# A change to a kernel

A Trainium2 kernel in Tile. Each change is traced through the code before it is run; then its result is given, and at the end why.

## The inputs

From the reference program:

~~~python
D_MODEL = 1024
BATCH = 1
SEQ = 512
DEPTH = 1
N_ATTN_HEADS = 8
SUB_HEAD_DIM = 64
V_HEAD_DIM = 2 * SUB_HEAD_DIM
ATTN_WIDTH = N_ATTN_HEADS * V_HEAD_DIM
ROPE_THETA = 10000.0
Q_BLOCK = 128
LAMBDA_BASE = 0.8
LAMBDA_AMP = 0.6
LAMBDA_RATE = 0.3
LRU_WIDTH = 1024
LRU_BLOCKS = 8
LRU_BLOCK_DIM = LRU_WIDTH // LRU_BLOCKS
CONV_WIDTH = 4
CONV_PAD_LEFT = (CONV_WIDTH - 1) // 2
CONV_PAD_RIGHT = CONV_WIDTH - 1 - CONV_PAD_LEFT
LRU_C = 8.0
N_DIRECTIONS = 2
N_GATED_BRANCHES = 2
PROJ_WIDTH = 3 * ATTN_WIDTH + 2 * LRU_WIDTH + N_GATED_BRANCHES * D_MODEL
SPLIT_POINTS = (ATTN_WIDTH, 2 * ATTN_WIDTH, 3 * ATTN_WIDTH,
                3 * ATTN_WIDTH + LRU_WIDTH, 3 * ATTN_WIDTH + 2 * LRU_WIDTH)
N_GROUPS = 4
EXPERTS_PER_GROUP = 4
N_EXPERTS = N_GROUPS * EXPERTS_PER_GROUP
TOP_K_IN_GROUP = 2
EXPERT_HIDDEN = 512
TOKEN_BLOCK = 128
RMS_EPS = 1e-6
kernel_name = "hybrid_diffattn_rglru_hmoe_encoder"
~~~

The reference program's inputs, by name, type and shape:

~~~text
x: float32 [1, 512, 1024]
norm1_gain: float32 [1, 1024]
w_in: float32 [1, 1024, 7168]
b_gates: float32 [1, 2048]
q_norm_gain: float32 [1, 64]
k_norm_gain: float32 [1, 64]
lambda_q1: float32 [1, 64]
lambda_k1: float32 [1, 64]
lambda_q2: float32 [1, 64]
lambda_k2: float32 [1, 64]
attn_subln_gain: float32 [1, 128]
w_attn_o: float32 [1, 1024, 1024]
conv_w: float32 [1, 4, 1024]
conv_b: float32 [1, 1024]
lru_wa: float32 [1, 2, 8, 128, 128]
lru_ba: float32 [1, 2, 1024]
lru_wi: float32 [1, 2, 8, 128, 128]
lru_bi: float32 [1, 2, 1024]
lru_lambda: float32 [1, 2, 1024]
w_lru_o: float32 [1, 1024, 1024]
w_out: float32 [1, 1024, 1024]
norm2_gain: float32 [1, 1024]
w_group_router: float32 [1, 1024, 4]
b_group_router: float32 [1, 4]
w_expert_router: float32 [1, 1024, 16]
b_expert_router: float32 [1, 16]
w_expert_gate: float32 [1, 16, 1024, 512]
w_expert_up: float32 [1, 16, 1024, 512]
w_expert_down: float32 [1, 16, 512, 1024]
~~~

## The kernel

This version passes the check below. Parts that the changes do not touch are left out, as marked.

~~~python
import math
from contextlib import ExitStack
import numpy as np
import concourse.bass as bass
import concourse.tile as tile
from concourse import bass_utils, mybir
from concourse._compat import with_exitstack
F32 = mybir.dt.float32
F32R = mybir.dt.float32r
BF16 = mybir.dt.bfloat16
U32 = mybir.dt.uint32
I32 = mybir.dt.int32
AF = mybir.ActivationFunctionType
ALU = mybir.AluOpType
AX = mybir.AxisListType
P = 128
D = 1024
S = 512
KD = D // P
NT = S // P
NH = 8
EPS = 1e-6
LAM_INIT = 0.8 - 0.6 * math.exp(-0.3 * 0)
N_EXP = 16
HID = 512
CAP = 104
NR = -(-S // CAP)
RAW = 3
GATES = ((4, 7), (), (4, 7), (1, 3, 5, 7))
RAW1 = 8
HOLD = 4
SOON = 2
EARLY = 1
P0 = 2
BEHIND = 29
FIRST = 3
HEAD = 18000
VALUES = 2500
LGATES = 13500
TURN = 1500
LOGITS = 1500
ROWS = S + P
PP = {}
_o = 0
for _n, _w in (("g1", 8), ("convw", 32), ("convb", 8), ("ba", 16), ("bi", 16), ("lam", 16),
               ("bg", 16), ("sub", 1), ("g2c", 8)):
    PP[_n] = (_o, _o + _w)
    _o += _w
NPP = _o
RW = {}
_o = 0
for _n, _w in (("qg", 64), ("kg", 64), ("lq1", 64), ("lk1", 64), ("lq2", 64), ("lk2", 64), ("g2", 1024), ("rb", 20)):
    RW[_n] = (_o, _o + _w)
    _o += _w
NRW = _o
CS = {}
_o = 0
for _n, _w in (("ident", P), ("tok", NT * 4), ("slot", 1), ("nslot", 1), ("beat", 32),
               ("cos", NT * 32), ("sin", NT * 32), ("tri", P), ("iota", P)):
    CS[_n] = (_o, _o + _w)
    _o += _w
NCS = _o
NCS0, NCS1 = CS["cos"][0], CS["tri"][0]
def _constants():
    c = np.zeros((P, NCS), np.float32)
    p = np.arange(P)
    def put(n, v):
        c[:, CS[n][0]:CS[n][1]] = np.asarray(v, np.float32).reshape(P, -1)
    put("ident", np.eye(P))
    put("tri", p[:, None] < p[None, :])
    put("iota", np.broadcast_to(p[None, :] + 1, (P, P)))
    pos = np.arange(S, dtype=np.float32)
    inv = np.float32(10000.0) ** (-np.arange(0, 64, 2, dtype=np.float32) / np.float32(64))
    ang = (pos[:, None] * inv[None, :].astype(np.float32)).astype(np.float32)
    put("cos", np.cos(ang).reshape(NT, P, 32).transpose(1, 0, 2))
    put("sin", np.sin(ang).reshape(NT, P, 32).transpose(1, 0, 2))
    tok = np.zeros((P, NT, 4))
    tok[:, :, 0] = 1.0
    tok[:, :, 1] = p[:, None]
    tok[:, :, 2] = P * np.arange(NT)[None, :]
    put("tok", tok)
    put("slot", S + p)
    put("nslot", -(S + p))
    i, j = np.arange(4)[:, None], np.arange(4)[None, :]
    put("beat", np.broadcast_to(np.concatenate([j < i, j > i], 1).reshape(1, 32), (P, 32)))
    return c
def _bc(ap, axis, n):
    a = ap.unsqueeze(axis)
    shape = list(a.shape)
    shape[axis] = n
    return a.broadcast_to(shape)
@with_exitstack
def hybrid_layer(ctx, tc, x, w_in, w_ao, w_lo, w_out, w_lg, w_rt, w_eg, w_eu, w_ed, pp, rw, cst, out):
    nc = tc.nc
    PE, ACT, DVE, POOL = nc.tensor, nc.scalar, nc.vector, nc.gpsimd
    mm = PE.matmul
    def f(ap):
        return ap.bitcast(F32)
    const = ctx.enter_context(tc.tile_pool(name="const", bufs=1))
    par = ctx.enter_context(tc.tile_pool(name="par", bufs=1))
    keep = ctx.enter_context(tc.tile_pool(name="keep", bufs=1))
    wraw = ctx.enter_context(tc.tile_pool(name="wraw", bufs=RAW))
    wspl = ctx.enter_context(tc.tile_pool(name="wspl", bufs=4))
    psp = ctx.enter_context(tc.tile_pool(name="psp", bufs=1, space=bass.MemoryType.PSUM))
    dram = ctx.enter_context(tc.tile_pool(name="dscr", bufs=1, space=bass.MemoryType.DRAM))
    def pj(name):
        return psp.tile([P, 512], F32, tag="J", name=name, bufs=2)
    def pss(name):
        return psp.tile([P, 512], F32, tag="S", name=name, bufs=3)
    def pm(name, dt=F32):
        return psp.tile([P, 512], dt, tag="M", name=name, bufs=3)
    C = const.tile([P, NCS0], F32, name="cst_sb")
    nc.gpsimd.dma_start(C, cst[:, 0:NCS0])
    PPt = const.tile([P, NPP], F32, name="pp_sb")
    nc.gpsimd.dma_start(PPt, pp)
    NRW1 = RW["g2"][0]
    n1 = tc.alloc_tile_pool(name="n1", bufs=1, side="right")
    R1 = n1.tile([P, NRW1], F32, name="rw_sb")
    nc.gpsimd.dma_start(R1, rw[0:1, 0:NRW1].broadcast_to([P, NRW1]))
    T1 = n1.tile([P, NCS1 - NCS0], F32, name="cst_tab")
    nc.gpsimd.dma_start(T1, cst[:, NCS0:NCS1])
    def cs(n):
        return C[:, CS[n][0]:CS[n][1]]
    def prm(n):
        return PPt[:, PP[n][0]:PP[n][1]]
    def row(n):
        return R1[:, RW[n][0]:RW[n][1]]
    places = {"rope": (keep, 1), "u0": (keep, 1), "u1": (keep, 1), "u2": (keep, 1), "raw": (wraw, RAW)}
    def unit(tag, shape, dt, name):
        pool, n = places[tag]
        return pool.tile(shape, dt, tag=tag, name=name, bufs=n)
    ident = cs("ident")
    mhalf = const.tile([P, 32], F32, name="mhalf")
    POOL.memset(mhalf, -0.5)
    def rpow(dst, src):
        n = src.free_size()
        return POOL.tensor_tensor(dst, src, mhalf[:, :n], op=ALU.pow)
    def split(dst_hi, dst_lo, src, eng=DVE):
        ACT.copy(dst_hi, src)
        eng.tensor_tensor(dst_lo, src, f(dst_hi), op=ALU.subtract)
    def load_split(src, name, behind=()):
        hs, ls_ = [], []
        for i in range(2):
            t = wraw.tile([P, 1024], F32, tag="raw", name=f"{name}_r{i}")
            nc.sync.dma_start(t, src[:, i * 1024:(i + 1) * 1024])
            hi = wspl.tile([P, 1024], F32R, tag="whi", name=f"{name}_h{i}")
            lo = wspl.tile([P, 1024], F32R, tag="wlo", name=f"{name}_l{i}")
            with ExitStack() as order:
                for ins in behind[i:i + 1]:
                    order.enter_context(tc.issue_after(ins))
                split(hi, lo, t)
            hs += [hi[:, q * 256:(q + 1) * 256] for q in range(4)]
            ls_ += [lo[:, q * 256:(q + 1) * 256] for q in range(4)]
        return hs, ls_
    def mm3(ps, wh, wl, ah, al, first=True, last=True):
        mm(ps, wh, ah, start=first, stop=False)
        mm(ps, wh, al, start=False, stop=False)
        return mm(ps, wl, ah, start=False, stop=last)
    hmp = ctx.enter_context(tc.tile_pool(name="hm", bufs=1))
    hT = [hmp.tile([P, KD, S], F32R, tag=f"hm{i}", name=f"hT{i}") for i in range(2)]
    xs = n1.tile([P, NT, D], F32, name="xs")
    for t in range(NT):
        nc.sync.dma_start(xs[:, t], x[t * P:(t + 1) * P])
    st1 = n1.tile([P, 3, NT], F32, name="st1")
    sqj = n1.tile([P, D], F32, name="sqj")
    for t in range(NT):
# ... lines 167 to 169 left out
        if t < NT - 2:
            DVE.tensor_scalar(xs[:, t], xs[:, t], st1[:, 2, t:t + 1], None, op0=ALU.mult)
    with tc.issue_after(lms.ins):
        for t in range(NT - 2, NT):
            for c in range(2 if t == NT - 1 else 1):
# ... lines 175 to 177 left out
    for k in range(KD):
        ps = pm(f"hps{k}")
        for t in range(NT):
            PE.transpose(ps[:, t * P:(t + 1) * P], xs[:, t, k * P:(k + 1) * P], ident)
        la = ACT.activation(hT[0][:, k], ps, AF.Copy, scale=g1[:, k:k + 1])
        if k == 2:
# ... lines 184 to 186 left out
    for i_ in (la, ld, lpw):
        par_order.enter_context(tc.issue_after(i_.ins))
    hb = par.tile([P, 64], F32, name="hb")
    DVE.tensor_scalar(hb[:, 0:16], prm("ba"), 0.5, None, op0=ALU.mult)
    DVE.tensor_scalar(hb[:, 16:32], prm("bi"), 0.5, None, op0=ALU.mult)
    DVE.tensor_scalar(hb[:, 32:48], prm("bg"), 0.5, None, op0=ALU.mult)
    sp = n1.tile([P, 8, 16], F32, name="sp")
# ... lines 194 to 210 left out
    sp2 = par.tile([P, 2, 16], F32, name="sp2")
# ... lines 212 to 214 left out
    lt = n1.tile([P, 2, 64], F32, name="lt")
    ls = par.tile([P, 4], F32, name="ls")
# ... lines 217 to 222 left out
    NEGLAM = ls[:, 3:4]
    rope = unit("rope", [P, 4, NT, 64], F32, "rope")
    kg8 = n1.tile([P, 64], F32, name="kg8")
    POOL.tensor_scalar(kg8, row("kg"), 8.0, None, op0=ALU.mult)
# ... lines 227 to 237 left out
    subg = par.tile([P, 1], F32, name="subg")
# ... lines 239 to 242 left out
    def h_(i, k):
        return hT[i][:, k]
    def go_on(last, n):
        for h in held:
            h[0] -= n
        due = [h for h in held if h[0] <= 0]
        for h in due:
            held.remove(h)
            with tc.issue_after(last.ins):
                h[1]()
    def proj_T(ps, w, cb, act):
        for k in range(KD):
            l = mm3(ps, w[0][k][:, cb * P:(cb + 1) * P], w[1][k][:, cb * P:(cb + 1) * P],
                act(0, k), act(1, k), k == 0, k == KD - 1)
            go_on(l, 3 * 512)
    def proj_N(ps, w, t, act):
        for k in range(KD):
            a, b = act[0][:, k, t * P:(t + 1) * P], act[1][:, k, t * P:(t + 1) * P]
            mm(ps, a, w[0][k], start=(k == 0), stop=False)
            mm(ps, a, w[1][k], start=False, stop=False)
            last = mm(ps, b, w[0][k], start=False, stop=(k == KD - 1))
            go_on(last, 3 * 256)
    gat = tc.alloc_tile_pool(name="gat", bufs=1)
    gT = gat.tile([P, KD, S], F32, name="gT")
    h2d = dram.tile([ROWS, D], F32, name="h2d")
    zt = gT[:, KD - 2:KD].rearrange("p k s -> p (k s)")
    with tc.issue_after(lpw.ins):
        POOL.memset(zt, 0.0)
        nc.gpsimd.dma_start(h2d[S:ROWS], zt)
        nc.gpsimd.dma_start(out[S:ROWS], zt)
    yp = tc.alloc_tile_pool(name="yl", bufs=1)
    yG = [yp.tile([P, 2, S], F32, tag=f"y{j}", name=f"yG{j}") for j in range(4)]
    yT = [[None] * 4, [None] * 4]
    lp = tc.alloc_tile_pool(name="lru", bufs=1, side="right", reuse_waits="tile")
    xpt = [lp.tile([P, S + 3], F32, name=f"xp{i}") for i in range(2)]
# ... lines 278 to 281 left out
    def gate_pieces(i, dst):
        w = []
        def piece(cb):
            if cb == 0:
                w.extend(load_split(w_in[20 + i], f"wg{i}"))
            j = 2 * i + cb
            ps = pj(f"gps{j}")
            proj_T(ps, w, cb, h_)
            ACT.activation(dst[:, j % 8], ps, AF.Tanh, bias=hb[:, 32 + j:33 + j], scale=0.5)
        return [lambda: piece(0), lambda: piece(1)]
    def gate_chunk(i, dst):
        for p_ in gate_pieces(i, dst):
            p_()
    def y_chunk(j, behind=()):
        wy = load_split(w_in[16 + j], f"wy{j}", behind)
        for cb in range(2):
            ps = pj(f"yps{j}{cb}")
            proj_T(ps, wy, cb, h_)
            ACT.copy(yG[j][:, cb], ps)
    def lru_front(j):
        wx = load_split(w_in[12 + j], f"wx{j}")
        wgr = wraw.tile([P, 1024], F32, tag="raw", name=f"wgr{j}")
        nc.sync.dma_start(wgr, w_lg[j])
        wgh = wspl.tile([P, 1024], F32R, tag="whi", name=f"wgh{j}")
        wgl = wspl.tile([P, 1024], F32R, tag="wlo", name=f"wgl{j}")
        split(wgh, wgl, wgr)
        ua = []
        tz = lp.tile([P, 4, S], F32, tag="tz", name=f"tz{j}", bufs=2)
        tu = lp.tile([P, 4, S], F32, tag="tu", name=f"tu{j}", bufs=2)
        for cb in range(2):
# ... lines 312 to 316 left out
            xr = lp.tile([P, S], F32, tag="xr", name=f"xr{c}", bufs=2)
# ... lines 318 to 320 left out
            xrh = lp.tile([P, S], F32R, tag="xrh", name=f"xrh{c}")
            xrl = lp.tile([P, S], F32R, tag="xrl", name=f"xrl{c}")
            split(xrh, xrl, xr)
            def lru_gates(cb=cb, c=c, xr=xr, xrh=xrh, xrl=xrl):
                for d in range(2):
# ... lines 326 to 332 left out
                    av = lp.tile([P, S], F32, tag=f"av{cb}{d}", name=f"av{c}_{d}", bufs=2)
# ... lines 334 to 337 left out
                    DVE.scalar_tensor_tensor(ti, ti, 1.0, xr, op0=ALU.add, op1=ALU.mult)
                    ua.append(av)
            held.append([LGATES, lru_gates])
        return ua, tz, tu
    def lru_back(j, ua, tz, tu):
        ACT.activation(tz, tz, AF.Sqrt)
        for cb in range(2):
            c = 2 * j + cb
            hs = []
            for d in range(2):
# ... lines 348 to 352 left out
                DVE.tensor_tensor_scan(ti[:, sl], av[:, sl], ti[:, sl], 0.0, op0=ALU.mult, op1=ALU.add)
                hs.append(ti)
            DVE.tensor_tensor(hs[0], hs[0], hs[1], op=ALU.add)
            DVE.scalar_tensor_tensor(hs[0], hs[0], 0.5, yG[j][:, cb], op0=ALU.mult, op1=ALU.mult)
        for i in range(2):
            if i and j < 3:
                yT[i][j] = unit(f"u{j}", [P, 2, S], F32R, f"yT{i}{j}")
            else:
                yT[i][j] = yp.tile([P, 2, S], F32R, tag=f"yl{j}" if i else f"y{j}", name=f"yT{i}{j}")
        split(yT[0][j], yT[1][j], tu[:, 0:2])
    y_chunk(0, (lsc.ins, la2.ins))
    f0 = lru_front(0)
    y_chunk(1)
# ... lines 366 to 381 left out
    late = ctx.enter_context(tc.tile_pool(name="late", bufs=1, side="right", reuse_waits="tile"))
    for tag in ("qr", "va", "vb", "q", "k0", "k1", "ee", "PT"):
        places[tag] = late, 2
    places["g2"] = late, 1
    g2r = unit("g2", [P, D], F32, "g2r")
    rbr = late.tile([P, 20], F32, name="rbr")
    wrt = late.tile([P, KD, 20], F32, name="wrt")
    at = tc.alloc_tile_pool(name="att", bufs=1, side="right", reuse_waits="tile")
    class Pair:
        pass
    def qk_half(pr, qi, tp):
        j = pr.j
        if tp == 0:
            pr.w = load_split(w_in[4 * qi + j], f"wqk{qi}{j}")
            pr.qr[qi] = unit("qr", [P, NT, 256], F32, f"qr{qi}{j}")
            pr.ss = at.tile([P, NT, 4], F32, tag="ss", name=f"ss{qi}{j}", bufs=2)
        qr, ss = pr.qr[qi], pr.ss
        ps = pj(f"qps{qi}{j}{tp}")
        for t2 in range(2):
            proj_N(ps[:, t2 * 256:(t2 + 1) * 256], pr.w, 2 * tp + t2, hT)
        tsl = slice(2 * tp, 2 * tp + 2)
        sq = at.tile([P, S], F32, tag="tmp", bufs=2, name=f"sq{qi}{j}{tp}")
# ... lines 404 to 409 left out
        t2t = at.tile([P, 2, 4, 64], F32, tag="tmp", bufs=2, name=f"t2{qi}{j}{tp}")
        rs_ = at.tile([P, 8], F32, tag="rk", bufs=2, name=f"rk{qi}{j}{tp}")
# ... lines 412 to 421 left out
    def v_half(pr, tp):
        j = pr.j
        if tp == 0:
            pr.w = load_split(w_in[8 + j], f"wv{j}")
            pr.vhl = {}
        vhl = unit("vb" if tp else "va", [P, 2, 2, 256], F32R, f"vhl{j}{tp}")
        ps = pj(f"vps{j}{tp}")
        for t2 in range(2):
            proj_N(ps[:, t2 * 256:(t2 + 1) * 256], pr.w, 2 * tp + t2, hT)
# ... lines 431 to 434 left out
    def stack(pr, hh, qi):
        j = pr.j
        ps = pm(f"tps{qi}{j}{hh}")
        for t in range(NT):
            PE.transpose(ps[:, t * P:(t + 1) * P], pr.qr[qi][:, t, hh * P:(hh + 1) * P], ident)
        names = ("q",) if qi == 0 else ("k0", "k1")
        st = [unit(n, [P, 2, S], F32R, f"st_{n}{j}{hh}") for n in names]
        for s in range(2):
            own, oth = slice(64 * s, 64 * s + 64), slice(64 - 64 * s, 128 - 64 * s)
# ... lines 444 to 452 left out
    def new_pair(j):
        pr = Pair()
        pr.j, pr.qr, pr.st, pr.s0s, pr.on = j, {}, {}, {}, {}
        return pr
    def scores(pr, hh, t):
        h = 2 * pr.j + hh
        if t == 0:
            pr.s0s[hh] = at.tile([P, NT], F32, tag="s0s", name=f"s0s{h}", bufs=2)
            pr.on[hh] = at.tile([P, NT, P], F32, tag="on", name=f"on{h}", bufs=2)
        mx = at.tile([P, 6], F32, tag="mx", name=f"mx{h}{t}", bufs=3)
        ee = unit("ee", [P, 2, S], F32, f"ee{h}{t}")
        for c in range(2):
            ps = pss(f"sps{h}{t}{c}")
            q = pr.st[hh, 0, c, 0][:, t * P:(t + 1) * P]
            mm(ps, q, pr.st[hh, 1, c, 0], start=True, stop=False)
            l = mm(ps, q, pr.st[hh, 1, c, 1], start=False, stop=True)
            go_on(l, 2 * 512)
            DVE.tensor_reduce(mx[:, c:c + 1], ps, axis=AX.X, op=ALU.max, negate=True)
            ACT.activation(ee[:, c], ps, AF.Exp, bias=mx[:, c:c + 1],
                           accum_out=(pr.s0s[hh][:, t:t + 1] if c == 0 else mx[:, 3:4]))
        return mx, ee
    def apply_v(pr, hh, t, mx, ee):
# ... lines 475 to 477 left out
        DVE.scalar_tensor_tensor(ee[:, 0], ee[:, 1], mx[:, 5:6], ee[:, 0], op0=ALU.mult, op1=ALU.add)
        pt = pm(f"pps{h}{t}")
        for kb in range(NT):
            PE.transpose(pt[:, kb * P:(kb + 1) * P], ee[:, 0, kb * P:(kb + 1) * P], ident)
        PT = unit("PT", [P, 2, S], F32R, f"PT{h}_{t}")
        split(PT[:, 0], PT[:, 1], pt)
        def outputs():
            po = pm(f"ops{h}{t}")
            for i in range(2):
                for kb in range(NT):
                    mm(po[:, 0:256], PT[:, i, kb * P:(kb + 1) * P], pr.vhl[kb // 2][:, kb % 2, hh],
                       start=(kb == 0 and i == 0), stop=(kb == NT - 1 and i == 1))
            ACT.copy(pr.on[hh][:, t], po[:, P:256])
            DVE.tensor_tensor(pr.on[hh][:, t], pr.on[hh][:, t], po[:, 0:P], op=ALU.add)
            if t == NT - 1:
                finish_head(pr, hh)
        held.append([VALUES, outputs])
    def finish_head(pr, hh):
        h = 2 * pr.j + hh
        on, s0s = pr.on[hh], pr.s0s[hh]
        so = at.tile([P, 3, NT], F32, tag="so", name=f"so{h}", bufs=2)
        sj = at.tile([P, P], BF16, tag="sj", name=f"sj{h}")
# ... lines 500 to 505 left out
        def turn():
            pt = pm(f"otp{h}")
            for t in range(NT):
                PE.transpose(pt[:, t * P:(t + 1) * P], on[:, t], ident)
            if pr.j < 3:
                ACT.activation(oT[pr.j][:, hh], pt, AF.Copy, scale=subg)
            else:
                hi, lo = new_o(h)
                ACT.activation(hi, pt, AF.Copy, scale=subg)
                DVE.scalar_tensor_tensor(lo, pt, subg, f(hi), op0=ALU.mult, op1=ALU.subtract)
        held.append([HEAD, turn])
    oS = {}
    def new_o(h):
        o = unit(("qr", "qr", "va", "vb", "q", "k0", "k1", "ee")[h], [P, 2, S], F32R, f"o{h}")
        oS[h] = o[:, 0], o[:, 1]
        return oS[h]
    def split_o(h):
        split(*new_o(h), oT[h // 2][:, h % 2])
    def pieces(pr):
        return [lambda qi=qi, tp=tp: qk_half(pr, qi, tp) for qi in range(2) for tp in range(2)] + \
               [lambda tp=tp: v_half(pr, tp) for tp in range(2)]
    def lru_out(i):
        w = load_split(w_lo[i], f"wlo{i}")
        for cb in range(2):
            j = 2 * i + cb
            ps = pj(f"lps{j}")
            proj_T(ps, w, cb, lambda i_, k: yT[i_][k // 2][:, k % 2])
            DVE.scalar_tensor_tensor(gT[:, j], gT[:, j], 1.0, ps, op0=ALU.add, op1=ALU.mult)
    nc.gpsimd.dma_start(wrt, w_rt)
    nc.gpsimd.dma_start(g2r, rw[0:1, RW["g2"][0]:RW["g2"][1]].broadcast_to([P, D]))
    nc.gpsimd.dma_start(rbr, rw[0:1, RW["rb"][0]:RW["rb"][1]].broadcast_to([P, 20]))
    DVE.scalar_tensor_tensor(wrt, wrt, math.sqrt(D), _bc(prm("g2c"), 2, 20), op0=ALU.mult, op1=ALU.mult)
    POOL.tensor_scalar(g2r, g2r, math.sqrt(D), None, op0=ALU.mult)
    pr = new_pair(0)
    pcs = pieces(pr)
    pcs[0]()
    lru_out(0)
    pcs[1]()
    lru_out(1)
    pcs[2]()
    pcs[3]()
    lru_out(2)
    stack(pr, 0, 0)
    stack(pr, 0, 1)
    pcs[4]()
    pcs[5]()
    lru_out(3)
    yp.release()
    oT = [unit(f"u{j}", [P, 2, S], F32, f"oT{j}") for j in range(3)]
    gap = tc.alloc_tile_pool(name="ga", bufs=1, reuse_waits="tile")
    gA = gap.tile([P, KD, S], F32, name="gA")
    gates = [p_ for i in range(4) for p_ in gate_pieces(i, gA)]
    for j in range(4):
        nxt = new_pair(j + 1) if j < 3 else None
        beside = [[] for _ in range(2 * NT)]
        beside[0] += [lambda: stack(pr, 1, 0)]
        beside[1] += [lambda: stack(pr, 1, 1)]
        if nxt:
            for n, p_ in zip((0, 1, 2, 3, 5, 6), pieces(nxt)):
                beside[n].append(p_)
            beside[5].append(lambda: stack(nxt, 0, 0))
            beside[6].append(lambda: stack(nxt, 0, 1))
            for n in GATES[j]:
                beside[n].append(gates.pop(0))
        else:
            for n, h in ((2, 0), (2, 1), (3, 2), (4, 3), (5, 4), (6, 5)):
                beside[n].append(lambda h=h: split_o(h))
            for n in GATES[j]:
                beside[n].append(gates.pop(0))
        steps = [(hh, t) for hh in range(2) for t in range(NT)]
        sm = {0: scores(pr, *steps[0])}
        for n, (hh, t) in enumerate(steps):
            for p_ in beside[n][:-1]:
                p_()
            if n + 1 < len(steps):
                sm[n + 1] = scores(pr, *steps[n + 1])
            apply_v(pr, hh, t, *sm.pop(n))
            for p_ in beside[n][-1:]:
                p_()
        pr = nxt
    mT = [hmp.tile([P, KD, S], F32R, tag=f"hm{i}", name=f"mT{i}") for i in range(2)]
    for i in range(4):
        w = load_split(w_ao[i], f"wao{i}")
        for cb in range(2):
            j = 2 * i + cb
            ps = pj(f"aps{j}")
            proj_T(ps, w, cb, lambda i_, k: oS[k][i_])
            DVE.scalar_tensor_tensor(gA[:, j], gA[:, j], 1.0, ps, op0=ALU.add, op1=ALU.mult)
            DVE.tensor_tensor(gA[:, j], gA[:, j], gT[:, j], op=ALU.add)
            ACT.activation(mT[0][:, j], gA[:, j], AF.Copy, scale=0.5)
            DVE.scalar_tensor_tensor(mT[1][:, j], gA[:, j], 0.5, f(mT[0][:, j]), op0=ALU.mult, op1=ALU.subtract)
    at.release()
    gap.release()
    gat.release()
    mraw1 = ctx.enter_context(tc.tile_pool(name="mraw1", bufs=1, side="right", reuse_waits="tile"))
    places["mr"] = mraw1, RAW1 - 3
    places["h2"] = mraw1, 2
    places["sq"] = mraw1, 1
    places["y2"] = mraw1, 1
    x2 = [unit(tag, [P, D], F32, f"x2_{tag}") for tag in ("u0", "u1", "u2", "rope")]
    h2 = {}
    x2Ts = unit("sq", [P, 2, 512], F32, "x2Ts")
    npost = [0]
    for t in range(NT):
        nc.gpsimd.dma_start(x2[t], x[t * P:(t + 1) * P])
    ms = ctx.enter_context(tc.tile_pool(name="ms", bufs=1, side="right", reuse_waits="tile"))
    rp = tc.alloc_tile_pool(name="router", bufs=1, side="right", reuse_waits="tile")
    st2 = rp.tile([P, 5, NT], F32, name="st2")
    rs = st2[:, 4]
    lg = rp.tile([P, NT, 5, 4], F32, name="lg")
    lg1 = rp.tile([P, NT, 20], F32, name="lg1")
    goh = rp.tile([P, NT, 4], F32, name="goh")
    cnt = rp.tile([P, NT, 5, 4], F32, name="cnt")
    o1 = rp.tile([P, NT, 16], F32, name="o1")
    sqj2 = unit("y2", [P, 512], BF16, "sqj2")
    sel = ms.tile([P, NT, 16], BF16, name="sel")
    rank = ms.tile([P, NT, 16], F32, name="rank")
    rt = ms.tile([P, 2, P], F32, name="rt")
    nc.gpsimd.dma_start(rt, cst[:, NCS1:NCS].rearrange("p (c i) -> p c i", c=2))
    tri = rp.tile([P, P], BF16, name="tri")
    DVE.tensor_copy(tri, rt[:, 0])
    ones = rp.tile([P, P], BF16, name="ones")
    DVE.memset(ones, 1.0)
    V = ms.tile([P, NT, 16, 10], BF16, name="V")
    DVE.tensor_copy(V[:, :, :, 0:4], _bc(cs("tok").rearrange("p (t c) -> p t c", t=NT), 2, 16))
    iota, slot, nslot = rt[:, 1], cs("slot"), cs("nslot")
    def post(t, part, c0, c1, then, eng=None):
        n = c1 - c0
        sq_ = ACT.activation(sqj2[:, 0:n], x2[t][:, c0:c1], AF.Square, accum_out=st2[:, part, t:t + 1])
        pt = pm(f"x2ps{t}{part}")
        for k in range(n // P):
            PE.transpose(pt[:, k * P:(k + 1) * P], x2[t][:, c0 + k * P:c0 + (k + 1) * P], ident)
        x2T = x2Ts[:, npost[0] % 2, 0:n]
        npost[0] += 1
        c_ = ACT.copy(x2T, pt[:, 0:n])
        def logits():
            pl = pss(f"lps2{t}{part}")
            for k in range(n // P):
                mm(pl[:, 0:20], x2T[:, k * P:(k + 1) * P], wrt[:, c0 // P + k], start=(k == 0), stop=(k == n // P - 1))
            return then(pl[:, 0:20])
        held.append([LOGITS, logits])
        return c_.ins
    def residual(t, ps, c0, c1):
        xsl = x2[t][:, c0:c1]
        DVE.tensor_tensor(xsl, xsl, ps, op=ALU.add)
    def scaled(eng, t, c0, c1):
        i = t // 2, c0 // 512
        if c0 % 512 == 0 and t % 2 == 0:
            h2[i] = unit("h2", [P, 2, 512], F32, f"h2_{t}{c0}")
        half = h2[i][:, t % 2]
        i_ = eng.tensor_tensor(half[:, c0 % 512:(c1 - 1) % 512 + 1], x2[t][:, c0:c1], g2r[:, c0:c1], op=ALU.mult)
        if c1 % 512 == 0:
            nc.sync.dma_start(h2d[t * P:(t + 1) * P, c1 - 512:c1], half)
        return i_.ins
    def post_a(t):
        scaled(POOL, t, 0, 512)
        post(t, 0, 0, 512, lambda pl: DVE.tensor_copy(lg1[:, t], pl))
    def post_b(t):
        scaled(POOL, t, 512, 768)
        post(t, 1, 512, 768, lambda pl: DVE.tensor_tensor(lg1[:, t], lg1[:, t], pl, op=ALU.add))
        DVE.scalar_tensor_tensor(st2[:, 3, t:t + 1], st2[:, 0, t:t + 1], D * EPS, st2[:, 1, t:t + 1],
                                 op0=ALU.add, op1=ALU.add)
    for i in range(3):
        w = load_split(w_out[i], f"wo{i}")
        for tp in range(2):
            ps = pj(f"wops{i}{tp}")
            for t2 in range(2):
                proj_N(ps[:, t2 * 256:(t2 + 1) * 256], w, 2 * tp + t2, mT)
            for t in (2 * tp, 2 * tp + 1):
                residual(t, ps[:, (t % 2) * 256:(t % 2 + 1) * 256], i * 256, (i + 1) * 256)
                if i:
                    held.append([TURN, lambda t=t, i=i: (None, post_a, post_b)[i](t)])
    beat = _bc(cs("beat").rearrange("p (i j) -> p i j", i=4), 1, 5)
    pr = pss("rank")
    def route(t):
        l_ = lg[:, t]
        bt = rp.tile([P, 5, 4, 8], F32, tag="bt", name=f"bt{t}")
        DVE.tensor_tensor(bt[:, :, :, 0:4], _bc(l_, 2, 4), _bc(l_, 3, 4), op=ALU.is_ge)
        DVE.tensor_tensor(bt[:, :, :, 4:8], _bc(l_, 2, 4), _bc(l_, 3, 4), op=ALU.is_gt)
        DVE.tensor_tensor(bt, bt, beat, op=ALU.mult)
        DVE.tensor_reduce(cnt[:, t], bt, axis=AX.X, op=ALU.add)
        DVE.tensor_scalar(goh[:, t], cnt[:, t, 0], 0.5, None, op0=ALU.is_lt)
        sel_ = DVE.scalar_tensor_tensor(sel[:, t].rearrange("p (g e) -> p g e", g=4), cnt[:, t, 1:5], 1.5, _bc(goh[:, t], 2, 4),
                                 op0=ALU.is_lt, op1=ALU.mult)
        DVE.scalar_tensor_tensor(o1[:, t].rearrange("p (g e) -> p g e", g=4), cnt[:, t, 1:5], 0.5, _bc(goh[:, t], 2, 4),
                                 op0=ALU.is_lt, op1=ALU.mult)
        block = pr[:, 16 * t:16 * (t + 1)]
        mm(block, tri, sel[:, t], start=(t == 0), stop=True)
        rank_(t)
        block = pr[:, 16 * (t + 1):16 * (t + 2)]
        for u in range(t + 1):
            mm(block, ones, sel[:, u], start=(u == 0), stop=(t == NT - 1 and u == t))
        return sel_.ins
    def rank_(t):
        DVE.scalar_tensor_tensor(rank[:, t], pr[:, 16 * t:16 * (t + 1)], 1.0, sel[:, t], op0=ALU.add, op1=ALU.mult)
    class Slots:
        def __init__(self, e, r, pool, n):
            self.e, self.r, self.pool, self.n = e, r, pool, n
            self.M = pool.tile([P, NT, CAP], BF16, tag="M", name=f"M{e}_{r}", bufs=3)
            self.ps = pm(f"slt{e}_{r}")
            self.sums = pool.tile([CAP, 4], F32, tag="svt", name=f"svt{e}_{r}", bufs=6)
            self.ix = pool.tile([CAP, 1], U32, tag="ix", name=f"ix{e}_{r}", bufs=6)
            self.wt, self.rs = self.sums[:, 1:2], self.sums[:, 2:3]
        def some(self, t0, t1):
            e, r, M, n = self.e, self.r, self.M, self.n
            rr = rank[:, t0:t1, e]
            if r:
                rr = self.pool.tile([P, NT], F32, tag="rr", name=f"rr{e}_{r}")
                DVE.tensor_scalar(rr, rank[:, :, e], float(-r * CAP), None, op0=ALU.add)
            DVE.tensor_tensor(M[:, t0:t1], _bc(iota[:, 0:CAP], 1, t1 - t0), _bc(rr, 2, CAP), op=ALU.is_equal)
            for t in range(t0, t1):
                mm(self.ps[0:CAP, 0:n], M[:, t], V[:, t, e, 0:n], start=(t == 0), stop=(t == NT - 1))
        def sum_(self, i0, i1):
            ps = self.ps[0:CAP, 1 + 3 * i0:1 + 3 * i1].rearrange("p (a b) -> p a b", b=3)
            DVE.tensor_reduce(self.sums[:, i0:i1], ps, axis=AX.X, op=ALU.add)
        def ids(self):
            sums = self.sums
            self.sum_(0, self.n // 3)
            DVE.tensor_scalar(sums[:, 3:4], self.ps[0:CAP, 0:1], nslot[0:CAP], slot[0:CAP], op0=ALU.mult, op1=ALU.add)
            return DVE.tensor_tensor(self.ix, sums[:, 3:4], sums[:, 0:1], op=ALU.add)
        def weights(self):
            self.ps = pm(f"slw{self.e}")
            for t in range(NT):
                mm(self.ps[0:CAP, 4:10], self.M[:, t], V[:, t, self.e, 4:10], start=(t == 0), stop=(t == NT - 1))
            self.sum_(1, 3)
    def post_c(t):
        rs_ = st2[:, 4, t:t + 1]
        def then(pl):
            DVE.scalar_tensor_tensor(lg[:, t].rearrange("p g e -> p (g e)"), pl, rs_, lg1[:, t], op0=ALU.mult, op1=ALU.add)
            return route(t)
        c_ = post(t, 2, 768, D, then)
        DVE.tensor_tensor(st2[:, 3, t:t + 1], st2[:, 3, t:t + 1], st2[:, 2, t:t + 1], op=ALU.add)
        rpow(rs_, st2[:, 3, t:t + 1])
        DVE.scalar_tensor_tensor(lg1[:, t], lg1[:, t], rs_, rbr, op0=ALU.mult, op1=ALU.add)
        return c_
    w = load_split(w_out[3], "wo3")
    for t in range(NT):
        ps = pj(f"wopt{t}")
        proj_N(ps[:, 0:256], w, t, mT)
        residual(t, ps[:, 0:256], 768, D)
        if t < NT - 1:
            held.append([TURN, lambda t=t: (post_c(t), scaled(POOL, t, 768, D), nc.gpsimd.dma_start(out[t * P:(t + 1) * P], x2[t]))])
    while held:
        held.pop(0)[1]()
    sq3 = post_c(NT - 1)
    h2_3 = scaled(POOL, NT - 1, 768, D)
    last_logits = held.pop(0)[1]
    sel3 = last_logits()
    first = Slots(0, 0, ms, 4)
    with tc.issue_after(sel3):
        first.some(0, NT - 1)
    def gather(ix, dst):
        return nc.gpsimd.indirect_dma_start(out=dst, out_offset=None, in_=h2d,
                                     in_offset=bass.IndirectOffsetOnAxis(ap=ix, axis=0))
    def scatter_add(ix, src):
        nc.gpsimd.indirect_dma_start(out=out, out_offset=bass.IndirectOffsetOnAxis(ap=ix, axis=0),
                                     in_=src, in_offset=None, compute_op=ALU.add)
    hx = hmp.tile([P, KD, S], F32R, tag="hm0", name="hx").rearrange("p k s -> p (k s)")
    hy = f(hmp.tile([P, KD, S], F32R, tag="hm1", name="hy").rearrange("p k s -> p (k s)"))
    def place(buf, n, e):
        i = 2 * n + e % 2
        return buf[:, i * D:(i + 1) * D]
    ids = {}
    y2 = unit("y2", [P, D], F32, "y2")
    def numbers(e):
        if e:
            sl = Slots(e, 0, ms, 4 if e < FIRST else 10)
            sl.some(0, NT)
        else:
            sl = first
            sl.some(NT - 1, NT)
        ids[e] = sl, None
        return sl.ids()
    def fetch(e):
        sl = ids[e][0]
        ids[e] = sl, place(hy, 0, e)[0:CAP]
        return gather(*(sl.ix, ids[e][1]))
    def tokens(e):
        return numbers(e), fetch(e)
    ix0, g0 = tokens(0)
    with tc.issue_after(ix0.ins):
        ix1, g1 = tokens(1)
    with tc.issue_after(ix1.ins):
        ix2 = numbers(2)
    w_order = ExitStack()
    for i_ in (ix2, g1):
        w_order.enter_context(tc.issue_after(i_.ins))
    gl, el = lg[:, :, 0], lg[:, :, 1:5].rearrange("p t g e -> p t (g e)")
    gm = rp.tile([P, NT], F32, name="gm")
    DVE.tensor_reduce(gm, gl, axis=AX.X, op=ALU.max)
    ge_ = rp.tile([P, NT, 4], F32, name="gexp")
    DVE.tensor_tensor(ge_, gl, _bc(gm, 2, 4), op=ALU.subtract)
    ACT.activation(ge_, ge_, AF.Exp)
    gw = rp.tile([P, NT], F32, name="gw")
    DVE.tensor_reduce(gw, ge_, axis=AX.X, op=ALU.add)
    DVE.reciprocal(gw, gw)
    o2 = rp.tile([P, NT, 16], F32, name="o2")
    DVE.tensor_tensor(o2, sel, o1, op=ALU.subtract)
    m12 = rp.tile([P, 2, NT], F32, name="m12")
    comb = rp.tile([P, NT, 16], F32, name="comb")
    for i, o_ in enumerate((o1, o2)):
        DVE.tensor_tensor(comb, o_, el, op=ALU.mult)
        DVE.tensor_reduce(m12[:, i], comb, axis=AX.X, op=ALU.add)
    w2 = rp.tile([P, 3, NT], F32, name="w2")
    DVE.tensor_tensor(w2[:, 0], m12[:, 1], m12[:, 0], op=ALU.subtract)
    ACT.activation(w2[:, 0], w2[:, 0], AF.Exp)
    DVE.tensor_scalar(w2[:, 1], w2[:, 0], 1.0, None, op0=ALU.add)
    DVE.reciprocal(w2[:, 1], w2[:, 1])
    DVE.tensor_tensor(w2[:, 1], w2[:, 1], gw, op=ALU.mult)
    DVE.tensor_tensor(w2[:, 1], w2[:, 1], rs, op=ALU.mult)
    DVE.tensor_tensor(w2[:, 2], w2[:, 1], w2[:, 0], op=ALU.mult)
    DVE.tensor_tensor(o1, o1, _bc(w2[:, 1], 2, 16), op=ALU.mult)
    DVE.tensor_tensor(o2, o2, _bc(w2[:, 2], 2, 16), op=ALU.mult)
    DVE.tensor_tensor(comb, o1, o2, op=ALU.add)
    for part in range(3):
        DVE.tensor_copy(V[:, :, :, 7 + part], _bc(rs, 2, 16))
        if part < 2:
            DVE.tensor_tensor(rs, rs, V[:, :, 0, 7 + part], op=ALU.subtract)
    for part in range(3):
        lv = DVE.tensor_copy(V[:, :, :, 4 + part], comb)
        if part < 2:
            DVE.tensor_tensor(comb, comb, V[:, :, :, 4 + part], op=ALU.subtract)
    cmax = rp.tile([P, 1], F32, name="cmax")
    DVE.tensor_reduce(cmax, pr[:, 16 * NT:16 * (NT + 1)], axis=AX.X, op=ALU.max)
    cmi = ms.tile([P, 1], I32, name="cmi")
    DVE.tensor_copy(cmi, cmax)
    nc.gpsimd.dma_start(out[S - P:S], x2[NT - 1])
    w_order.close()
    rp.release()
    mo = ctx.enter_context(tc.tile_pool(name="moe", bufs=1, side="right", reuse_waits="tile"))
    raws = ["va", "vb", "PT", "PT", "ee", "k1", "q", "k0", "qr", "qr", "va", "vb", "q", "k0", "k1", "ee"] + \
        ["mr"] * (RAW1 - 3) + ["raw"] * RAW + ["sq", "u0", "u1", "u2", "rope", "h2", "h2", "g2"]
    nload = [0]
    def load(src, name):
        t = unit(raws[nload[0] % len(raws)], [P, 1024], F32, name)
        nload[0] += 1
        if BEHIND < nload[0] <= len(raws):
            with tc.issue_after(g1.ins):
                nc.gpsimd.dma_start(t, src)
        else:
            nc.sync.dma_start(t, src)
        return t
    def load_split_e(src, name):
        t = load(src, name)
        with ExitStack() as order:
            if SOON < nload[0] <= HOLD:
                order.enter_context(tc.issue_after(sq3))
                order.enter_context(tc.issue_after((lv if nload[0] > SOON + EARLY else ix1).ins))
                order.enter_context(tc.issue_after(h2_3))
            return split_e(t, name, DVE)
    def split_e(t, name, eng=DVE):
        hi = wspl.tile([P, 1024], F32R, tag="whi", name=name + "_h")
        lo = wspl.tile([P, 1024], F32R, tag="wlo", name=name + "_l")
        split(hi, lo, t, eng)
        return hi, lo
    identc = ident[0:CAP, 0:CAP]
    def part(buf, n, e):
        return place(buf, n, e)[:, 0:KD * CAP].rearrange("p (k c) -> p k c", k=KD)
    def turn(name, src, k0, dst):
        ps = pm(name)
        for k in range(4):
            tr_ = PE.transpose(ps[:, k * CAP:(k + 1) * CAP], src[:, (k0 + k) * P:(k0 + k + 1) * P], identc)
        v = ps[:, 0:4 * CAP].rearrange("p (k c) -> p k c", k=4)
        if len(dst) == 2:
            split(*dst, v)
        else:
            ACT.copy(dst[0], v)
        return tr_.ins
    def prep(e):
        xs_ = [part(hx, i, e) for i in range(2)]
        return xs_, [lambda k0=k0: turn(f"xgp{e}{k0}", ids[e][1], k0, [q[:, k0:k0 + 4] for q in xs_]) for k0 in (0, 4)]
    def gate_up(e, gi, wsrc, x_, between):
        pg = pj(f"mgu{e}{gi}")
        for c in range(4):
            wh, wl = load_split_e(wsrc[e, c], f"we{e}{gi}{c}")
            for kk in range(2):
                k = 2 * c + kk
                mm3_(pg[0:CAP], x_[0][:, k], x_[1][:, k], wh[:, kk * HID:(kk + 1) * HID], wl[:, kk * HID:(kk + 1) * HID],
                     k == 0, k == KD - 1)
            for p_ in between.get(c, ()):
                p_()
        return pg[0:CAP]
    def mm3_(ps, ah, al, wh, wl, first, last):
        mm(ps, ah, wh, start=first, stop=False)
        mm(ps, ah, wl, start=False, stop=False)
        last_mm[0] = mm(ps, al, wh, start=False, stop=last).ins
    last_mm = [None]
    def behind(p_):
        with tc.issue_after(last_mm[0]):
            return p_()
    si_ins = []
    def hidden(i, sl, pg, pu):
        i %= 2
        si = place(hy, 1, 1)[0:CAP, i * HID:(i + 1) * HID]
        ACT.activation(si, pg, AF.Silu, scale=sl.rs)
        si_ins.append(DVE.scalar_tensor_tensor(si, si, sl.wt, pu, op0=ALU.mult, op1=ALU.mult).ins)
        return si
    def down(e, ht, between):
        py = [pss(f"py{e}{n}")[0:CAP] for n in range(2)]
        raw = [load(w_ed[e, k], f"wd{e}{k}") for k in range(4)]
        order = ExitStack()
        for k in range(4):
            if e == N_EXP - 1 and k == 1:
                order.enter_context(tc.issue_after(si_ins[-1]))
            wh, wl = split_e(raw[k], f"wd{e}{k}")
            for n in range(2):
                sl = slice(n * 512, (n + 1) * 512)
                mm3_(py[n], ht[0][:, k], ht[1][:, k], wh[:, sl], wl[:, sl], k == 0, k == 3)
            for p_ in between.get(k, ()):
                p_()
        add_out(ids[e][0].ix, py, (y2 if e % 2 else place(hy, 1, 0))[0:CAP])
        order.close()
    def add_out(ix, py, y):
        for n in range(2):
            ACT.copy(y[:, n * 512:(n + 1) * 512], py[n])
        scatter_add(ix, y)
    def hid_t(name, dt=F32R):
        return mo.tile([P, 4, CAP], dt, tag=name[0:2], name=name)
    xe, todo = prep(0)
    with tc.issue_after([p_() for p_ in todo][-1]):
        fetch(2)
    hid = {}
    for e in range(N_EXP + 1):
        if e < N_EXP:
            if e < FIRST:
                ids[e][0].weights()
        early = {}
# ... lines 933 to 948 left out
        if e < N_EXP:
            pu = gate_up(e, 1, w_eu, xe, {0: {P0: todo}, 1: {n: [lambda p_=p_: behind(p_)] for n, p_ in enumerate(todo)}}.get(e, {}))
            si = hidden(e, ids[e][0], pg, pu)
        xe = xn
    hf2 = hmp.tile([P, KD, S], F32, tag="hm0", name="hf2").rearrange("p k s -> p (k s)")
    rv = nc.values_load(cmi[0:1, 0:1], min_val=0, max_val=S)
    with tc.If(rv > CAP):
        for e in range(N_EXP):
            for r in range(1, NR):
                sl = Slots(e, r, ms, 10)
                sl.some(0, NT)
                sl.ids()
                xg = place(hy, 0, r)[0:CAP]
                gather(sl.ix, xg)
                xf = part(hf2, 0, r)
                for k0 in (0, 4):
                    turn(f"fxp{e}_{r}{k0}", xg, k0, [xf[:, k0:k0 + 4]])
                pgu = []
                for gi, wsrc in ((0, w_eg), (1, w_eu)):
                    pg = pj(f"fgu{e}{r}{gi}")[0:CAP]
                    for c in range(4):
                        w = load(wsrc[e, c], f"fw{e}{r}{gi}{c}").rearrange("p (a b) -> p a b", a=2)
                        for kk in range(2):
                            k = 2 * c + kk
                            mm(pg, xf[:, k], w[:, kk], start=(k == 0), stop=(k == KD - 1))
                    pgu.append(pg)
                si = hidden(r, sl, *pgu)
                hf = hid_t(f"hhf{e}_{r}", F32)
                turn(f"fpt{e}{r}", si, 0, [hf])
                py = [pss(f"fpy{e}_{r}{n}")[0:CAP] for n in range(2)]
                for k in range(4):
                    w = load(w_ed[e, k], f"fwd{e}{r}{k}")
                    for n in range(2):
                        mm(py[n], hf[:, k], w[:, n * 512:(n + 1) * 512], start=(k == 0), stop=(k == 3))
                add_out(sl.ix, py, place(hy, 1, 0)[0:CAP])
def kernel(**inputs):
    import concourse.bacc as _bacc
    from concourse.bass_utils import run_bass_kernel_spmd as _run
    g = {k: np.asarray(v) for k, v in inputs.items()}
    def cols(w):
        n = w.shape[1]
        return w.reshape(KD, P, n // 256, 256).transpose(2, 1, 0, 3).reshape(n // 256, P, 2048)
    def ppart(a):
        a = a.reshape(-1, KD, P)
        return a.transpose(2, 0, 1).reshape(P, -1)
    pp = np.zeros((P, NPP), np.float32)
    def put(n, v):
        pp[:v.shape[0], PP[n][0]:PP[n][1]] = v
# ... lines 997 to 1013 left out
    def gu(w):
        return w.reshape(N_EXP, 4, 2, P, HID).transpose(0, 1, 3, 2, 4).reshape(N_EXP, 4, P, 1024)
# ... lines 1016 to 1033 left out
    for name, a in arr.items():
        a = np.ascontiguousarray(a)
        arrays[f"in_{name}_dram"] = a
        args.append(nc.dram_tensor(f"in_{name}_dram", a.shape, mybir.dt.from_np(a.dtype), kind="ExternalInput").ap())
    out = nc.dram_tensor("out_0_dram", (ROWS, D), F32, kind="ExternalOutput").ap()
    with tile.TileContext(nc) as tc:
        hybrid_layer(tc, *args, out)
    r = _run(nc, [arrays], core_ids=[0])
    return r.results[0]["out_0_dram"][:S].reshape(1, S, D)
~~~

## The check

Each version is built for the chip and then run in the instruction-level simulator with its race detector on. The run must end, and the outputs must be finite and agree with the reference within bounds. A version can fail by a data race, a semaphore race, a deadlock, NaN or inf, wrong values, a read of memory that it has not written, or a refusal by the build. The simulator fills memory that was never written with NaN and refuses most reads of bytes that still belong to an earlier tile. Tile gives a tile its slot at its first write; tiles of one tag take their slots in the order in which the code first writes them, while other ready work may be reordered; a deadlock over slots is found when the kernel is built. The race detector takes semaphore waits and drains, with what follows from them, as order. Queue order serves between TensorE's matmuls and transposes, except in the row-tile case below; on another engine it does not order a compute instruction's write after an earlier compute instruction's read, whatever the distance. It also counts as data races, when nothing orders them, two engines on one PSUM bank and 32-partition quadrant, reads included; two matmuls from different row tiles of one tiling mode into one bank and quadrant; and two Pool instructions in which different Q7 cores both read or both write the same 16 partitions, the cores being counted from each operand's start partition. A wait on an engine's compute instruction covers its earlier compute instructions. Most reads of SBUF or PSUM bytes last written under another tensor's name are refused, padding included.

## Change 1, to the kernel above

~~~diff
--- before.py
+++ after.py
@@ -35,6 +35,7 @@
 BEHIND = 29
 FIRST = 3
 HEAD = 18000
+IDLE = (2, 6, 5, 5, 14)
 VALUES = 2500
 LGATES = 13500
 TURN = 1500
@@ -634,7 +635,9 @@
         sq_ = ACT.activation(sqj2[:, 0:n], x2[t][:, c0:c1], AF.Square, accum_out=st2[:, part, t:t + 1])
         pt = pm(f"x2ps{t}{part}")
         for k in range(n // P):
-            PE.transpose(pt[:, k * P:(k + 1) * P], x2[t][:, c0 + k * P:c0 + (k + 1) * P], ident)
+            tr_ = PE.transpose(pt[:, k * P:(k + 1) * P], x2[t][:, c0 + k * P:c0 + (k + 1) * P], ident)
+        if (t, part) == (NT - 1, 2):
+            stay_busy(0, tr_.ins)
         x2T = x2Ts[:, npost[0] % 2, 0:n]
         npost[0] += 1
         c_ = ACT.copy(x2T, pt[:, 0:n])
@@ -675,6 +678,13 @@
                 residual(t, ps[:, (t % 2) * 256:(t % 2 + 1) * 256], i * 256, (i + 1) * 256)
                 if i:
                     held.append([TURN, lambda t=t, i=i: (None, post_a, post_b)[i](t)])
+    idle = rp.tile([P, 512], BF16, name="idle2")
+    DVE.memset(idle, 1.0)
+    idle_to, counted = [], []
+    def stay_busy(i, behind):
+        with tc.issue_after(behind):
+            for _ in range(IDLE[i]):
+                mm(idle_to[0], ones, idle, start=True, stop=True)
     beat = _bc(cs("beat").rearrange("p (i j) -> p i j", i=4), 1, 5)
     pr = pss("rank")
     def route(t):
@@ -694,7 +704,9 @@
         rank_(t)
         block = pr[:, 16 * (t + 1):16 * (t + 2)]
         for u in range(t + 1):
-            mm(block, ones, sel[:, u], start=(u == 0), stop=(t == NT - 1 and u == t))
+            l_ = mm(block, ones, sel[:, u], start=(u == 0), stop=(t == NT - 1 and u == t))
+        if t == NT - 2:
+            counted.append(l_.ins)
         return sel_.ins
     def rank_(t):
         DVE.scalar_tensor_tensor(rank[:, t], pr[:, 16 * t:16 * (t + 1)], 1.0, sel[:, t], op0=ALU.add, op1=ALU.mult)
@@ -714,7 +726,9 @@
                 DVE.tensor_scalar(rr, rank[:, :, e], float(-r * CAP), None, op0=ALU.add)
             DVE.tensor_tensor(M[:, t0:t1], _bc(iota[:, 0:CAP], 1, t1 - t0), _bc(rr, 2, CAP), op=ALU.is_equal)
             for t in range(t0, t1):
-                mm(self.ps[0:CAP, 0:n], M[:, t], V[:, t, e, 0:n], start=(t == 0), stop=(t == NT - 1))
+                l_ = mm(self.ps[0:CAP, 0:n], M[:, t], V[:, t, e, 0:n], start=(t == 0), stop=(t == NT - 1))
+            if r == 0 and e < FIRST and t1 == NT:
+                stay_busy(2 + e, l_.ins)
         def sum_(self, i0, i1):
             ps = self.ps[0:CAP, 1 + 3 * i0:1 + 3 * i1].rearrange("p (a b) -> p a b", b=3)
             DVE.tensor_reduce(self.sums[:, i0:i1], ps, axis=AX.X, op=ALU.add)
@@ -747,6 +761,8 @@
             held.append([TURN, lambda t=t: (post_c(t), scaled(POOL, t, 768, D), nc.gpsimd.dma_start(out[t * P:(t + 1) * P], x2[t]))])
     while held:
         held.pop(0)[1]()
+    idle_to.append(pj("idle_ps2"))
+    stay_busy(1, counted[0])
     sq3 = post_c(NT - 1)
     h2_3 = scaled(POOL, NT - 1, 768, D)
     last_logits = held.pop(0)[1]
~~~

### Trace

1. Hunks in order.
- `IDLE = (2, 6, 5, 5, 14)`: five counts.
- `post`: keeps the last transpose as `tr_`; for `(NT - 1, 2)` it calls `stay_busy(0, tr_.ins)`.
- New `idle` [128, 512] BF16 in `rp`, a DVE memset, lists `idle_to` and `counted`, and `stay_busy`, which issues full-bank matmuls into `idle_to[0]`.
- `route`: the ones-matmul result is kept in `l_`; at t = 2 it goes into `counted`.
- `Slots.some`: the last matmul is kept, with `stay_busy(2 + e, ...)` for r = 0, e < 3, t1 = 4.
- Before `post_c(NT - 1)`: `pj("idle_ps2")` takes tag J (2 slots), then `stay_busy(1, counted[0])`.

2. Is every name bound at its call? `post` names `stay_busy`, which is defined further down, but calls it only for t = 3, part 2. `post_c(NT - 1)` comes after both the definition and `idle_to.append(...)`. `counted` is filled by `route(2)`, reached through the held `post_c(2)` and its held `logits`. `go_on` runs both during `proj_N` of t = 3; `while held:` would drain what is left. In `route`, `l_` first names `lg[:, t]`; both readers (the `bt` compares) come before the rebinding. The names are bound.

3. Indices. `first.some(0, NT - 1)` has t1 = 3, so it makes no call. `numbers(0)` runs some(3, 4) and uses IDLE[2] = 5. `numbers(1)` uses IDLE[3] = 5, and `numbers(2)` uses IDLE[4] = 14. From e = 3 on the condition is false, and the fallback has r ≥ 1. Thirty-two extra matmuls are issued in all, and the highest index is 4 of 5 entries.

4. Operands. `ones` is [128, 128] BF16 and `idle` [128, 512] BF16, both in SBUF; the output is [128, 512] F32, 2048 bytes, exactly one bank. Contraction is 128 and output partitions are 128: legal. `DVE.memset(ones, 1.0)` and `DVE.memset(idle, 1.0)` write both inputs under their own names before any read.

5. Can the idle writes spoil an accumulation? Each has `start=True`, which clears written-bits only in its own bank, as the Trainium skill on PSUM states. `pr` is an S tile, the slot sums are M tiles, and `idle_ps2` is a J tile. Open groups in `pr` and `slt0_0` keep their bits. Bank conflict: wopt2 and wopt3 hold the two J slots first, and each is read by DVE in `residual`. `idle_ps2` takes wopt2's slot after that read. No other engine touches it afterwards.

6. Could tag J deadlock? First writes run wopt2, wopt3, idle_ps2, then mgu00, mgu01. mgu00 follows wopt3; mgu01 needs the release of the idle tile or of mgu00, and the idle tile's comes after the 14 matmuls behind e = 2's last slot matmul. Those need `rank`, V and an M-tag slot, nothing from gate_up. The write order inside the idle tile is batch 1 (behind route(2)), then 0 (behind t = 3's transposes), then 2, 3, 4: it runs forward with the code. No cycle. mgu01 starts with `start=True`, and its reads cover only what it wrote.

7. Lifetimes: the last idle matmul is traced in `numbers(2)`, before `rp.release()`. `mo` has `reuse_waits="tile"`, so its tiles wait for PE's reads. The memset likewise waits for earlier users of the space.

8. Space. `idle` adds 1024 bytes per partition to `rp`, which sits on top of the right side with `late`, `mraw1` and `ms`, while `const`, `par`, `keep`, `wraw`, `wspl` and `hm` stay on the left. A rough sum is near 208 KiB, so bytes are needed, each tile rounded up to 32.
- const: 736 + 512 + 128 = 1376.
- par, printed tiles only: 256 + 128 + 32 + 32 = 448.
- keep: 4 × 4096 = 16384. wraw: 3 × 4096 = 12288. wspl: 8 × 4096 = 32768. hm: 2 × 16384 = 32768.
- Left total: 96032.
- late: eight tags × 2 × 4096 = 65536, g2 4096, rbr 96, wrt 640: 70368.
- mraw1: mr 5, h2 2, sq 1, y2 1, at 4096 each: 36864.
- ms: sel 128, rank 256, rt 1024, V 1280, cmi 32, M 3 × 832 = 2496, svt 192, ix 192, rr 32: 5632.
- rp before: st2 96, lg 320, lg1 320, goh 64, cnt 320, o1 256, tri 256, ones 256, bt 640, gm 32, gexp 64, gw 32, o2 256, m12 32, comb 256, w2 64, cmax 32: 3296.

9. Totals. Before the change: 96032 + 70368 + 36864 + 5632 + 3296 = 212192. The Trainium skill on SBUF gives 224 KiB active less 16 KiB of descriptor scratch, about 208 KiB, which is 212992 bytes. The passing code fits with 800 bytes over, consistent with its passing. After the change `rp` is 4320 and the total 213216: 224 bytes past the limit.

10. Does anything lower that sum? `at`, `gap` and `gat` are released before `mraw1`, and `n1`, `lp` and `yp` are not counted. `late`, `mraw1`, `ms` and the left pools are all entered on `ctx` and stay open. `mo` replaces `rp` only later: two tags (assuming hh and hl) × 1664 = 3328, giving 212224, which fits, so the `rp` stage is the peak. Omitted lines can only add `par` tiles. Without the 32-byte rounding the small tiles save 52 + 44 + 16 + 308 + 92 = 512 bytes, for 212704, which would fit. The finding therefore rests on the rounding and on the exact limit.

11. Weighing. Order, banks, slots and names all close: the riskiest new access, the idle bank beside `residual`'s read, is closed by the J slot's release. What remains is the 1024-byte tile against 800 spare bytes. With tiles padded to 32 bytes per partition, the forecast is that the build finds no room for the `router` pool and refuses before anything runs. The margin is small, so a pass stays possible.

Verdict before the run: the build refuses it (chance of passing: 36 in 100).

### Result

The version was refused by the build.

~~~text
ValueError: Not enough space for pool "router" with 4.21875 kb per partition, max_allocated=0 in MemoryType.SB. There was 3.84375 kb per partition left
  Pool allocated at kernel.py:613
  line 1056, in kernel: hybrid_layer(tc, *args, out)
~~~

## Trying a fix

Steps 8 to 11 found it: `router` asks for 4.21875 kb, the 4320 bytes of step 9, and 3.84375 kb, 3936 bytes, are left. `idle` must shrink by at least 384 bytes; 256 columns save 512, and doubled counts stream as many columns in all.

~~~diff
--- before.py
+++ after.py
@@ -36,5 +36,5 @@
 FIRST = 3
 HEAD = 18000
-IDLE = (2, 6, 5, 5, 14)
+IDLE = (4, 12, 10, 10, 28)
 VALUES = 2500
 LGATES = 13500
@@ -679,5 +679,5 @@
                 if i:
                     held.append([TURN, lambda t=t, i=i: (None, post_a, post_b)[i](t)])
-    idle = rp.tile([P, 512], BF16, name="idle2")
+    idle = rp.tile([P, 256], BF16, name="idle2")
     DVE.memset(idle, 1.0)
     idle_to, counted = [], []
@@ -685,5 +685,5 @@
         with tc.issue_after(behind):
             for _ in range(IDLE[i]):
-                mm(idle_to[0], ones, idle, start=True, stop=True)
+                mm(idle_to[0][:, 0:256], ones, idle, start=True, stop=True)
     beat = _bc(cs("beat").rearrange("p (i j) -> p i j", i=4), 1, 5)
     pr = pss("rank")
~~~

`router` falls to 3808 bytes, 128 under the 3936 left, and `mo` opens only after its release. The matmuls become 64 of 256 columns into one half of the same J bank, each with `start=True`, in queue order. `mgu01` later starts its own group over its reads. The remaining risk is an order or slot fault hidden by the early refusal, since nothing has run yet; the trace of the banks and J slots makes that unlikely. Chance of passing: 87 in 100.

The patched version passed the check.

The run confirms that 3808 bytes for `router` fit and that no hidden order or slot fault shows in the simulator; the patched version was not run on a chip. The patch cures the fault for the check. The smaller tile is what makes room; the doubled counts were not tested alone. Given up are the full-bank writes. "must shrink" is too strong: `idle` could also lie in the `y2` slot, whose 4096 bytes `sqj2` fills to 1024.

## Why change 1 failed

The message shows the rule: a pool has to fit as a whole in what SBUF has left. Its 4.21875 kb for `router` is the sum of the tiles, each rounded up to 32 bytes per partition. While `rp` is open, the pools entered on `ctx` stay open, so nothing makes room. Before the change, 640 spare bytes protected these lines.

On a chip. The build refuses this version, so no program exists and nothing reaches a chip.

The trace in hindsight. The forecast was right, by the real cause. Steps 8 to 10 decided it.

Step 9 is false in two numbers. "fits with 800 bytes over": the message gives 3936 − 3296 = 640. "224 bytes past the limit": 4320 − 3936 = 384. Step 11 repeats the first in "800 spare bytes". The missing 160 bytes are in nothing printed.

The result settles step 10's open doubt: the rounding to 32 bytes holds, since unrounded tiles would make `rp` 4228 bytes. The pass of the patched version agrees with the sum for `router`.

To carry over. When a change adds a tile to a pool near the peak of SBUF use, add up every pool open at that point in bytes, for each tag `bufs` times its largest tile rounded up to 32 per partition. Tiles in unseen lines can shrink the margin; a scratch tile can be made narrower, or go into the unused part of a larger tag's slot.
